# A change to a kernel

A Trainium2 kernel in raw Bass. Each change is traced through the code before it is run; then its result is given, and at the end why.

## The inputs

From the reference program:

~~~python
D_MODEL = 1024
BATCH = 1
SEQ = 512
DEPTH = 2
CHUNK = 64
Q_BLOCK = 128
CONV_K = 4
EPS = 1e-6
GLA_HEADS = 4
GLA_DK = 64
GLA_DV = 128
GLA_QK = GLA_HEADS * GLA_DK
GLA_WIDTH = GLA_HEADS * GLA_DV
GLA_GATE_RANK = 16
GLA_GATE_TEMP = 16.0
DIFF_HEADS = 4
DIFF_DH = 64
DIFF_DV = 2 * DIFF_DH
DIFF_QK = DIFF_HEADS * 2 * DIFF_DH
DIFF_WIDTH = DIFF_HEADS * DIFF_DV
MIX_WIDTH = GLA_WIDTH + DIFF_WIDTH
GLA_CONV_WIDTH = 2 * GLA_QK + GLA_WIDTH
SPLIT_SIZES = (GLA_QK, GLA_QK, GLA_WIDTH, GLA_GATE_RANK, GLA_WIDTH,
               DIFF_QK, DIFF_QK, DIFF_WIDTH, DIFF_WIDTH)
IN_WIDTH = 2 * GLA_QK + 2 * GLA_WIDTH + GLA_GATE_RANK + 2 * DIFF_QK + 2 * DIFF_WIDTH
DEPTH_2 = 1
CHUNK_2 = 128
A_WIDTH = D_MODEL
A_HEADS = 8
A_HEAD_DIM = A_WIDTH // A_HEADS
B_WIDTH = D_MODEL
B_GROUPS = 16
B_GROUP_DIM = B_WIDTH // B_GROUPS
CONV_WIDTH = 3
D_FF = ((8 * D_MODEL // 3 + 127) // 128) * 128
N_IN = 2 * A_WIDTH + 3 * B_WIDTH + 2 * D_MODEL
_drawn_inputs = setup_inputs
def setup_inputs(seed=0):
    out = dict(first_inputs(seed))
    for name, value in second_inputs(seed + 1).items():
        if name != "x":
            out[name + "_2"] = value
    return out
def setup_inputs(seed=0):
    import zlib
    import numpy as np
    out = dict(_drawn_inputs(seed))
    spreads = {}
    factors = {'norm_g': 7.128,
     'w_gk': 3.165,
     'b_gk': 8.0,
     'gla_norm_g': 8.0,
     'qn_g': 8.0,
     'kn_g': 8.0,
     'lam_q1': 5.909,
     'lam_k1': 4.574,
     'lam_q2': 4.798,
     'lam_k2': 6.183,
     'diff_norm_g': 8.0,
     'sgu_norm_2': 200.0,
     'sgu_b_2': 200.0,
     'ffn2_norm_2': 83.912,
     'ffn1_norm_2': 8.0,
     'ffn1_w_in_2': 2.867,
     'ffn1_w_out_2': 2.875,
     'mix_norm_2': 5.925}
    for name, (base, spread) in spreads.items():
        noise = np.random.default_rng([zlib.crc32(name.encode()), seed]).standard_normal(out[name].shape)
        drawn = base * np.exp(spread * noise) if base else spread * noise
        out[name] = __import__('jax').numpy.asarray(drawn.astype(out[name].dtype))
    for name, factor in factors.items():
        out[name] = (out[name] * factor).astype(out[name].dtype)
    return out
~~~

## The kernel

This version passes the check below. Parts that the changes do not touch are left out, as marked.

~~~python
import math
from contextlib import ExitStack
import numpy as np
import concourse.bass as bass
import concourse.mybir as mybir
F32 = mybir.dt.float32
F32R = mybir.dt.float32r
ALU = mybir.AluOpType
ACT = mybir.ActivationFunctionType
AX_X = mybir.AxisListType.X
P = 128
D = 1024
S = 512
KT = D // P
TB = S // P
EPS = 1e-6
LAYERS = 2
CHUNK = 64
NCH = S // CHUNK
HEADS = 4
DK = 64
RANK = 16
CONV_K = 4
GLA_QK = 256
WIDTH = 512
D_FF = 2816
FT = D_FF // P
FH = FT // 2
CW = 16 * P
# ... lines 30 to 32 left out
L_UNITS = L_Q + L_K + L_V + L_CONV + L_Z + L_OUT
# ... lines 34 to 36 left out
FFN_CHUNKS = FT + 2 * KT
UNIT0 = {"layer0": 0, "layer1": L_UNITS, "ffn1": 2 * L_UNITS}
UNIT0["mixer"] = UNIT0["ffn1"] + FFN_UNITS
UNIT0["ffn2"] = UNIT0["mixer"] + M_UNITS
CHUNK0 = {"layer0": 0, "layer1": L_UNITS, "ffn1": 2 * L_UNITS}
# ... lines 42 to 47 stand in the diff
LATE_BUFS = 3
ADA_COLS = 4
def layer_order():
    parts = [("part", stage, j, p) for stage, n in
             (("conv", L_CONV), ("k", L_K), ("q", L_Q), ("v", L_V), ("z", L_Z))
             for j in range(n) for p in range(4)]
    after = {}
# ... lines 55 to 67 left out
    for tb in range(TB):
        put(21 + tb, "turn_v", tb)
    put(25, "k_sums", 1)
    for tb in range(TB):
        put(25 + 2 * tb, "outer", tb)
    put(26, "k_norm")
    for tb in range(TB):
# ... lines 75 to 87 left out
    for tb in range(TB):
# ... lines 89 to 91 left out
    for tb in range(TB):
# ... lines 93 to 99 left out
    for tb in range(TB):
        put(55, "gated_r", 1, tb)
    for tb in range(TB):
# ... lines 103 to 126 left out
def build(nc, ins, out):
    ctx = ExitStack()
    with ctx:
        def sem(name):
            return ctx.enter_context(nc.semaphore(name))
# ... lines 132 to 134 left out
        cursor = [base]
        def at(name, shape, dt, offset):
            n = 4 * int(np.prod(shape[1:]))
            assert offset + n <= top, (name, offset + n, top)
            return nc.alloc_sbuf_tensor_at(name, shape, dt, offset=offset, align_bytes=4)
        def sb(name, shape, dt=F32):
            n = (4 * int(np.prod(shape[1:])) + 31) // 32 * 32
            t = at(name, shape, dt, cursor[0])
# ... lines 143 to 154 stand in the diff
        inchunk = sb("inchunk", [P, 2])
        inhalf = sb("inhalf", [P, 32])
        eps = sb("eps", [P, 3])
        spare = sb("spare", [P, 2])
        sumsq = sb("sumsq", [P, S])
        sq = sb("sq", [P, 2, S])
        tmp = sb("tmp", [P, 2, S])
        diag = sq[:, 1].rearrange("p (b c) -> p b c", b=TB)
        norm_sd = sb("norm_sd", [P, TB])
        norm_r = sb("norm_r", [P, TB])
        mod = sb("mod", [P, LAYERS, 24])
        b_ada = sb("b_ada", [P, LAYERS, 24])
        norm_g = sb("norm_g", [P, LAYERS, KT])
        gains = sb("gains", [P, 4, KT])
# ... lines 169 to 180 left out
        o_g = sb("o_g", [P, LAYERS, 2])
        o_rows = sb("o_rows", [2 * LAYERS, P])
        c_wide = sb("c_wide", [P, KT, 32])
# ... lines 184 to 189 stand in the diff
            t = at(name, shape, dt, cursor[0])
            cursor[0] += n
            return t
# ... lines 193 to 199 stand in the diff
        k_tok = place("k_tok", [P, TB, WIDTH])
        at_kf = cursor[0]
        kf = place("kf", [P, HEADS, S])
        at_v = cursor[0]
        v = place("v", [P, TB, WIDTH])
        at_zg = cursor[0]
        zg = place("zg", [P, TB, 2 * WIDTH])
        at_p = cursor[0]
        prob = place("prob", [P, 2, S])
        attn_t = place("attn_t", [P, 2, S])
# ... lines 210 to 215 stand in the diff
        smax = place("smax", [P, 2, 2])
        nbias = place("nbias", [P, 2, 2])
        zs = place("zs", [P, 2, 2])
        rz = place("rz", [P, TB, 2])
        share = place("share", [P, 2, 1])
        ss_o = place("ss_o", [P, 2, TB, HEADS])
# ... lines 222 to 228 stand in the diff
        soft = k_sq
        wr = at("wr", [P, KT, P], F32R, at_p)
        o_gla = at("o_gla", [P, TB, WIDTH], F32, at_conv + 4 * S * 4)
# ... lines 232 to 239 stand in the diff
        gate = place("gate", [P, 2, S])
        r_bc = place("r_bc", [P, S])
        cursor[0] = arena
        at_v2 = cursor[0]
        v2 = place("v2", [P, TB, D])
# ... lines 245 to 248 left out
        al = place("al", [P, KT, S], F32R)
        at_m = cursor[0]
        cv = place("cv", [P, KT, S])
        bh = at("bh", [P, KT, S], F32R, at_m)
        at_ml = cursor[0]
# ... lines 254 to 269 stand in the diff
        x_in = sem("x_in")
        c_in = sem("c_in")
        mod_in = sem("mod_in")
        mod_ready = sem("mod_ready")
        xn_ready = sem("xn_ready")
# ... lines 275 to 298 left out
        sq_used = sem("sq_used")
        sumsq_ready = sem("sumsq_ready")
# ... lines 301 to 303 left out
        norm_bc = sem("norm_bc")
        tmp_ready = sem("tmp_ready")
        high_ready = sem("high_ready")
        low_ready = sem("low_ready")
# ... lines 308 to 364 left out
        sgu_mm = sem("sgu_mm")
        sgu_free = sem("sgu_free")
        m_sig = sem("m_sig")
# ... lines 368 to 373 stand in the diff
                            ("sgb", 2 * 8), ("merge", 8), ("norm4", 8), ("ffn2", FT)):
            SPLIT0[name] = n
            n += count
        block = ctx.enter_context(nc.Block())
        segments = []
# ... lines 379 to 383 left out
        CHUNKS = sum(count for _, count, _ in segments)
# ... lines 385 to 391 left out
        def _(sp):
            sp.dma_start(c_col[:], ins["c_col"]).then_inc(c_in, 16)
            sp.dma_start(x[:], ins["x_t"]).then_inc(x_in, 16)
            for k in range(KT):
                sp.dma_start(ada_w[k][:], ins["w_ada"][0, k, :, 0:2 * D]).then_inc(ada_landed[k], 16)
                if k in (0, 5):
                    u = k // 5
                    sp.dma_start(raw[u][:], ins["layer0_stream"][u]).then_inc(raw_landed[u], 16)
            def load_pair(dram, size, i, chunk):
                for u in range(2):
                    sp.wait_ge(half_split, i * 2 + (chunk + u - 1))
                    sp.wait_ge(w_ready, i * 2 + (chunk + u - 1))
                    sp.dma_start(raw[u][:, 0:size], dram[i * 2 + u]).then_inc(raw_landed[u], 16)
            chunk = 2
            for n, (dram, count, size) in enumerate(segments):
# ... lines 407 to 409 left out
                else:
                    runs = ((0, count),)
                for c0, c1 in runs:
# ... lines 413 to 422 stand in the diff
            nc.gpsimd.memset(ident[:], 0.0).then_inc(pool_step, 1)
            nc.gpsimd.memset(later[:], 1.0 / 16).then_inc(pool_step, 1)
            nc.gpsimd.memset(glr[:], 1.0).then_inc(pool_step, 1)
            nc.gpsimd.memset(c_wide[:], 0.0).then_inc(pool_step, 1)
            pool.wait_ge(pool_step, 5)
            nc.gpsimd.affine_select(out=ident[:], in_=ident[:], compare_op=ALU.not_equal, fill=1.0, base=0,
# ... lines 429 to 446 stand in the diff
        def _(act):
            def small_loads():
                act.dma_start(b_ada[:], ins["b_ada"]).then_inc(mod_in, 16)
# ... lines 450 to 456 left out
                for half in range(2):
                    act.dma_start(wgk[half * RANK:(half + 1) * RANK], ins["w_gk"]).then_inc(small_in, 16)
# ... lines 459 to 461 left out
            def link(ins_):
                chain[0] += 1
                ins_.then_inc(act_step, 1)
                act.wait_ge(act_step, chain[0])
            def take_high(chunk, i=0):
                if isinstance(i, int) and chunk >= CHUNKS:
                    return
                u = chunk % 2
                act.wait_ge(raw_landed[u], i * 16 + (16 * (chunk // 2) + 16))
                nc.scalar.activation(wh[u][:], raw[u][:], ACT.Copy).then_inc(w_high, 1)
# ... lines 472 to 485 left out
            def squares(n, ms=range(KT)):
                for m in ms:
# ... lines 488 to 492 left out
                    if at_ >= 2:
                        act.wait_ge(sq_used, at_ - 1)
                    nc.scalar.activation(sq[:, m % 2], x[:, m], ACT.Square).then_inc(sq_ready, 1)
            def raw_high(n, gain, m):
# ... lines 497 to 502 stand in the diff
                        raw_high(n, gain, m)
                    squares(n, (m,))
                for j in range(count):
# ... lines 506 to 511 stand in the diff
                        take_high(chunk + j + 2)
                        both(2 * j + 1)
            def norm(n, splits=True):
                first = (0, CHUNK0["layer1"], CHUNK0["ffn1"], CHUNK0["mixer"], CHUNK0["ffn2"], CHUNKS)[n]
                if not splits:
                    take_high(first + 1)
                act.wait_ge(norm_ss, n + 1)
                nc.scalar.activation(norm_sd[:], ps[:, 6, 0:TB], ACT.Sqrt, bias=eps[:, 0:1],
                                     scale=1.0 / D).then_inc(norm_root, 1)
                if n == 0:
                    take_high(first)
                    take_high(first + 1)
                    act.wait_ge(ada_rows, 1)
                    nc.scalar.activation(tmp[:, 0], ps[:, 4], ACT.Copy).then_inc(rows_copied, 1)
                    act.wait_ge(mod_ready, 1)
                    for k in range(KT):
                        act.wait_ge(xn_ready, k + 1)
                        nc.scalar.activation(xh[:, k], xn[:, k], ACT.Identity, bias=mod[:, 0, k:k + 1],
                                             scale=mod[:, 0, 8 + k:9 + k]).then_inc(high_ready, 1)
                    act.wait_ge(lam_ready, 1)
# ... lines 532 to 540 stand in the diff
                nc.scalar.activation(dst, tmp[:, k % 2], ACT.Copy).then_inc(high_ready, 1)
            act.wait_ge(consts, N_CONST)
            squares(0)
            small_loads()
            for l in range(LAYERS):
                unit0 = UNIT0[f"layer{l}"]
                norm(l)
                def empty(stage, j, t):
                    unit = unit0 + PART0[stage] + j
                    u = unit % 2
                    act.wait_ge(tile_done, 2 * unit + t + 1)
# ... lines 552 to 572 left out
                def exps(s):
# ... lines 574 to 578 left out
                    for m, dst in enumerate((prob[:, s % 2, 0:n], ps[:, b + 1, 0:n])):
                        nc.scalar.activation(dst, ps[:, b + m, 0:n], ACT.Exp,
                                             bias=nbias[:, s % 2, m:m + 1],
                                             scale=r_qk[:, 1, qb, 2 * h + m:2 * h + m + 1],
# ... lines 583 to 590 left out
                def copy_o(s):
                    qb, h, _ = step(s)
# ... lines 593 to 595 left out
                for stage, *at_ in ORDER:
# ... lines 597 to 653 left out
                    elif stage == "q_norm":
# ... lines 655 to 659 left out
                        nc.scalar.activation(sd_o[:, 0], ss_o[:, 0], ACT.Sqrt, bias=eps[:, 1:2],
                                             scale=1.0 / P).then_inc(o_root, 1)
# ... lines 662 to 684 left out
                    elif stage == "diff_root":
                        nc.scalar.activation(spare[:, 0:1], eps[:, 0:1], ACT.Sqrt)
                        act.wait_ge(o_var, 2 * l + 2)
                        nc.scalar.activation(sd_o[:, 1], ss_o[:, 1], ACT.Sqrt, bias=eps[:, 0:1],
                                             scale=1.0 / P).then_inc(o_root, 1)
# ... lines 690 to 698 left out
            def ffn(name, n, late, next_gain=None):
                norm(n, splits=not late)
                if late:
                    act.wait_ge(norm_bc, n + 1)
                    nc.scalar.activation(r_bc[:], ps[:, 7], ACT.Copy).then_inc(r_copied, 1)
                unit, chunk = UNIT0[name], CHUNK0[name]
                split = SPLIT0[name]
                gate0 = 0 if name == "ffn1" else FT
                with act.Fori(0, FT // 2) as i:
                    for u in range(2):
                        if late:
                            act.wait_ge(gate_scaled, i * 2 + (gate0 + u + 1))
                            nc.scalar.activation(gate[:, u], gate[:, u], ACT.Silu).then_inc(ff_gate, 1)
                        else:
                            act.wait_ge(tile_done, i * 4 + (2 * unit + 2 * u + 1))
                            act.wait_ge(tmp_ready, i * 2 + (split + u - 1))
                            nc.scalar.activation(gate[:, u], ps[:, 2 * u], ACT.Silu).then_inc(ff_gate, 1)
                        act.wait_ge(tile_done, i * 4 + (2 * unit + 2 * u + 2))
                        take_high(chunk + 2 + u, i)
                        act.wait_ge(tmp_ready, i * 2 + (split + u + 1))
                        nc.scalar.activation(fh[:, bass.ds(i * 2 + u, 1)], tmp[:, u:u + 1], ACT.Copy
                                             ).then_inc(high_ready, 1)
# ... lines 721 to 726 stand in the diff
                        act.wait_ge(tile_done, 2 * (unit + m + 1))
# ... lines 728 to 735 stand in the diff
            ffn("ffn1", 2, True, gains[:, 1])
            norm(3, splits=False)
            unit, chunk = UNIT0["mixer"], CHUNK0["mixer"]
            act.wait_ge(diag_ready, 4)
            for j in range(M_V):
# ... lines 741 to 744 left out
                for t in range(2):
                    act.wait_ge(tile_done, 2 * unit + 2 * j + t + 1)
# ... lines 747 to 758 left out
            with act.Fori(0, M_U // 2) as i:
                for u in range(2):
                    for t in range(2):
                        act.wait_ge(tile_done, i * 4 + (2 * unit + 2 * u + t + 1))
# ... lines 763 to 772 left out
            with act.Fori(0, M_CX // 2) as i:
                for u in range(2):
                    act.wait_ge(tile_done, i * 4 + (2 * unit + 2 * u + 1))
                    act.wait_ge(m_prod, i * 2 + (u + 1))
                    nc.scalar.activation(gc[:, u], ps[:, 2 * u], ACT.Copy).then_inc(m_gc, 1)
                    act.wait_ge(tile_done, i * 4 + (2 * unit + 2 * u + 2))
# ... lines 779 to 781 left out
            for m in range(KT):
                high("sgb", 2 * m, ah[:, m])
                if m % 2:
                    act.wait_ge(tile_done, 2 * (unit + m // 2 + 1))
# ... lines 786 to 789 left out
            for j in range(KT):
                for t in range(2):
                    act.wait_ge(tile_done, 2 * unit + 4 * j + t + 1)
# ... lines 793 to 798 left out
                act.sem_inc(banks_free[0], 2)
                act.wait_ge(tile_done, 2 * unit + 4 * j + 4)
                take_high(chunk + 2 * j + 3)
                high("merge", j, mh[:, j])
            unit += M_MERGE
# ... lines 804 to 810 stand in the diff
                (w0, w1), (x0, x1) = wt, xk
                nc.tensor.matmul(bank_ap, w0, x0, start=first, stop=False)
                nc.tensor.matmul(bank_ap, w0, x1, start=False, stop=False)
                return nc.tensor.matmul(bank_ap, w1, x0, start=False, stop=last)
            def claim(i, unit, u):
                pe.wait_ge(banks_free[u], i * 2 + (unit + 2))
            def half_ready(i, chunk, u, half):
                pe.wait_ge(w_ready if half else half_split, i * 2 + (chunk + u + 1))
# ... lines 819 to 826 left out
            def feature_tile(u, t, moving):
                for k in range(KT):
                    cols = slice((t * KT + k) * P, (t * KT + k + 1) * P)
                    last = products(ps[:, 2 * u + t], (wh[u][:, cols], wl[u][:, cols]),
                                    (moving[0][:, k], moving[1][:, k]), k == 0, k == KT - 1)
                last.then_inc(tile_done, 1)
            def token_block(u, tb, bank):
                cols = slice(tb * P, tb * P + P)
# ... lines 835 to 849 left out
            def first_feature_unit(unit, chunk, moving, low0, sums_of=None):
                claim(0, unit, 0)
                chunk_ready(0, chunk, 0)
                for k in range(KT):
# ... lines 854 to 856 left out
                    for t in range(2):
                        cols = slice((t * KT + k) * P, (t * KT + k + 1) * P)
# ... lines 859 to 862 left out
            def first_token_unit(unit, chunk, u, low0=None, sums_of=None):
                claim(0, unit - u, u)
                chunk_ready(0, chunk - u, u)
                for k in range(KT):
# ... lines 867 to 871 left out
                    for tb in range(TB):
                        cols = slice(tb * P, tb * P + P)
# ... lines 874 to 898 left out
            def late_tile(n):
                k, buf, half = n % KT, n % LATE_BUFS, n // KT
                loads = [len(LATE_SETS[i // KT]) for i in range(n + 1) if i % LATE_BUFS == buf]
                pe.wait_ge(late_landed[buf], 16 * sum(loads))
                if k == 0 and half:
                    pe.wait_ge(late_rows, half)
# ... lines 905 to 921 left out
            def norm_sums(n, between=()):
                pe.wait_ge(sumsq_ready, n + 1)
                for tb in range(TB):
                    nc.tensor.matmul(ps[:, 6, tb:tb + 1], sumsq[:, tb * P:tb * P + P], ones[:, 0:1],
                                     start=(tb == 0), stop=False)
                gate_tiles(between)
                pe.wait_ge(sq_ready, (n + 1) * KT)
                for tb in range(TB):
# ... lines 930 to 935 stand in the diff
                                 stop=True).then_inc(norm_bc, 1)
            def norm(n):
                norm_sums(n)
                norm_spread(n)
            pe.wait_ge(consts, N_CONST)
            for l in range(LAYERS):
# ... lines 942 to 959 left out
                def part(stage, j, p):
                    unit = unit0 + PART0[stage] + j
                    u, t, half = unit % 2, p // 2, p % 2
# ... lines 963 to 968 left out
                    if stage in ("conv", "q"):
                        if half == 0:
                            half_ready(0, unit, 0, t)
                        for k in range(half * KT // 2, (half + 1) * KT // 2):
                            cols = slice((t * KT + k) * P, (t * KT + k + 1) * P)
# ... lines 974 to 989 left out
                def first_out(u, t, ks):
                    for k in ks:
                        cols = slice((t * KT + k) * P, (t * KT + k + 1) * P)
# ... lines 993 to 1017 left out
                def pv(s):
                    qb, h, _ = step(s)
# ... lines 1020 to 1198 left out
            def ffn(name, n, late):
# ... lines 1200 to 1212 left out
                def output_tile(i, m, low0=None):
                    claim(i, unit, m)
                    for half in range(2):
                        pe.wait_ge(half_split, i * 4 + (chunk + 2 * m + half + 1))
                        pe.wait_ge(w_ready, i * 4 + (chunk + 2 * m + half + 1))
                        for kk in range(FH):
                            k = half * FH + kk
                            if low0 is not None:
                                pe.wait_ge(low_ready, low0 + k + 1)
                            cols = slice(kk * P, kk * P + P)
                            last = products(ps[:, 2 * m], (wh[half][:, cols], wl[half][:, cols]),
                                            (fh[:, k], fl[:, k]), k == 0, k == FT - 1)
                        if half == 0:
                            last.then_inc(half_used, 1)
# ... lines 1227 to 1235 stand in the diff
            norm_spread(3)
            token_unit(0, unit, chunk, 1)
            token_unit(1, unit, chunk, 0)
            first_token_unit(unit + 3, chunk + 3, 1)
# ... lines 1240 to 1267 left out
            pe.wait_ge(low_ready, SPLIT0["sgb"] + 2 * KT)
# ... lines 1269 to 1275 left out
            first_feature_unit(unit, chunk, (mh, ml), SPLIT0["merge"])
            feature_unit(0, unit, chunk, 1, merged)
            with pe.Fori(1, M_OUT // 2) as i:
# ... lines 1279 to 1285 stand in the diff
            def link(ins_):
                chain[0] = chain[0] + 1
                ins_.then_inc(dve_step, 1)
                dve.wait_ge(dve_step, chain[0])
            def low(name, k, dst, hi):
                at_ = SPLIT0[name] + k
                dve.wait_ge(high_ready, at_ + 1)
                nc.vector.tensor_tensor(dst, tmp[:, k % 2], hi.bitcast(F32), ALU.subtract).then_inc(low_ready, 1)
            def tmp_free(name, k):
                at_ = SPLIT0[name] + k
                if at_ >= 2:
                    dve.wait_ge(low_ready, at_ - 1)
            def add_square(n, m):
# ... lines 1299 to 1302 left out
                else:
                    dve.wait_ge(sq_used, at_)
                    ins_ = nc.vector.tensor_tensor(sumsq[:], sumsq[:], sq[:, m % 2], ALU.add)
                ins_.then_inc(sq_used, 1)
                if m == KT - 2:
                    dve.wait_ge(sq_used, at_ + 1)
                    dve.sem_inc(sumsq_ready, 1)
            def norm_head(n):
                dve.wait_ge(norm_root, n + 1)
                dve.sem_inc(sq_used, 1)
                link(nc.vector.reciprocal(norm_r[:], norm_sd[:]))
                nc.vector.tensor_tensor(diag, ident[:].unsqueeze(1).to_broadcast([P, TB, P]),
                                        norm_r[:].unsqueeze(2).to_broadcast([P, TB, P]), ALU.mult
                                        ).then_inc(diag_ready, 1)
            def norm(n, gain, shift=None):
                if n:
                    norm_head(n)
# ... lines 1320 to 1330 stand in the diff
                                                       scalar=gain[:, k:k + 1], in1=ps[:, 7],
                                                       op0=ALU.mult, op1=ALU.mult).then_inc(tmp_ready, 1)
                    else:
                        link(nc.vector.tensor_tensor(tmp[:, k % 2], x[:, k], ps[:, 7], ALU.mult))
                        nc.vector.tensor_scalar(tmp[:, k % 2], tmp[:, k % 2], gain[:, k:k + 1],
                                                shift[:, k:k + 1], ALU.mult, ALU.add).then_inc(tmp_ready, 1)
                    if k:
# ... lines 1338 to 1343 stand in the diff
                    dve.sem_inc(tmp_ready, 1)
            def raw_low(n, gain, m):
                dve.wait_ge(high_ready, SPLIT0[f"norm{n}"] + m + 1)
                nc.vector.scalar_tensor_tensor(out=xl[:, m], in0=x[:, m], scalar=gain[:, m:m + 1],
                                               in1=xh[:, m].bitcast(F32), op0=ALU.mult, op1=ALU.subtract
                                               ).then_inc(low_ready, 1)
            def residual(n, unit, scale_of, whole_unit, late=False, gain=None):
                for m in range(KT):
                    j, t = (m, 0) if whole_unit else (m // 2, m % 2)
                    u = j % 2
                    if m:
# ... lines 1355 to 1360 stand in the diff
                        y_in = gate[:, m % 2]
                        link(nc.vector.tensor_tensor(y_in, ps[:, 2 * u + t], r_bc[:], ALU.mult))
                    nc.vector.scalar_tensor_tensor(out=x[:, m], in0=y_in, scalar=scale_of(m),
                                                   in1=x[:, m], op0=ALU.mult, op1=ALU.add
                                                   ).then_inc(x_ready, 1)
                    dve.wait_ge(x_ready, (n - 1) * KT + m + 1)
                    dve.sem_inc(banks_free[u], 2 if whole_unit else 1)
# ... lines 1368 to 1370 left out
            for u in range(2):
                dve.sem_inc(banks_free[u], 2)
# ... lines 1373 to 1379 left out
            for i, value in enumerate((EPS, 64 * EPS, 1.0)):
                nc.vector.memset(eps[:, i:i + 1], value).then_inc(consts, 1)
# ... lines 1382 to 1384 left out
            def modulation(l, mod_part, sums):
                blocks = sums.shape[1]
# ... lines 1387 to 1413 left out
            dve.wait_ge(norm_bc, 1)
# ... lines 1415 to 1419 left out
            dve.sem_inc(mod_ready, 1)
            dve.wait_ge(xn_ready, KT)
            for k in range(KT):
                if k >= 2:
                    dve.wait_ge(low_ready, k - 1)
                nc.vector.tensor_scalar(tmp[:, k % 2], xn[:, k], mod[:, 0, 8 + k:9 + k], mod[:, 0, k:k + 1],
                                        ALU.mult, ALU.add).then_inc(tmp_ready, 1)
                if k:
                    dve.wait_ge(tmp_ready, k)
                    first_low(k - 1)
            dve.wait_ge(tmp_ready, KT)
# ... lines 1431 to 1437 left out
            dve.wait_ge(dve_step, chain[0])
            rank_weights(0)
            link(nc.vector.tensor_scalar(qkg[:], qkg[:], DK ** -0.5, None, ALU.mult))
            nc.vector.tensor_reduce(lam_s[:], lam_p[:], AX_X, ALU.add).then_inc(lam_ready, 1)
# ... lines 1442 to 1448 stand in the diff
                    for ll in range(LAYERS):
                        link(nc.vector.scalar_tensor_tensor(out=neglam[:, ll:ll + 1], in0=lam_e[:, ll, 1:2],
                                                            scalar=-lam_init(ll), in1=lam_e[:, ll, 0:1],
                                                            op0=ALU.add, op1=ALU.subtract))
# ... lines 1453 to 1495 left out
                for stage, *at_ in ORDER:
# ... lines 1497 to 1562 left out
                    elif stage == "q_squares":
# ... lines 1564 to 1568 left out
                        half = q[:, at_[0][0]:at_[0][1] + 1]
# ... lines 1570 to 1619 left out
                residual(l + 1, unit0 + L_UNITS - L_OUT, lambda m: mod[:, l, 16 + m:17 + m], False,
                         gain=gains[:, 0] if l == LAYERS - 1 else None)
            def ffn(name, n, gain, late=False, next_gain=None):
# ... lines 1623 to 1627 left out
                unit, split = UNIT0[name], SPLIT0[name]
# ... lines 1629 to 1689 left out
            for m in range(KT):
# ... lines 1691 to 1696 left out
                dve.sem_inc(sgu_free, 1)
                nc.vector.tensor_tensor(tmp[:, 0], tmp[:, 0], u2[:, m], ALU.mult).then_inc(tmp_ready, 1)
                u, t = m // 2 % 2, m % 2
                dve.wait_ge(tile_done, 2 * (unit + m // 2) + t + 1)
                tmp_free("sgb", 2 * m + 1)
                nc.vector.tensor_tensor(tmp[:, 1], ps[:, 2 * u + t], cv[:, m], ALU.mult
                                        ).then_inc(tmp_ready, 1)
                dve.wait_ge(tmp_ready, SPLIT0["sgb"] + 2 * m + 2)
                dve.sem_inc(banks_free[u], 1)
# ... lines 1706 to 1708 left out
            for j in range(KT):
                dve.wait_ge(m_sig, 2 * j + 2)
                dve.wait_ge(tile_done, 2 * unit + 4 * j + 4)
# ... lines 1712 to 1714 left out
                dve.sem_inc(banks_free[1], 2)
                nc.vector.tensor_tensor(tmp[:, j % 2], gc[:, 0], gc[:, 1], ALU.add).then_inc(tmp_ready, 1)
                dve.wait_ge(tmp_ready, SPLIT0["merge"] + j + 1)
                dve.sem_inc(m_sig_used, 2)
                low("merge", j, ml[:, j], mh[:, j])
# ... lines 1720 to 1726 stand in the diff
    n = a.shape[1] // P
    both = np.stack([_tiles(a).reshape(P, KT, n, P), _tiles(b).reshape(P, KT, n, P)])
    return both.transpose(3, 1, 0, 2, 4).reshape(n, P, CW)
# ... lines 1730 to 1742 left out
def kernel(x, c, w_ada, b_ada, norm_g, w_in, conv_w, w_gk, b_gk, gla_norm_g, qn_g, kn_g, lam_q1, lam_k1,
# ... lines 1744 to 1766 left out
    at, cols = 0, {}
    for name, n in (("gq", 256), ("gk", 256), ("gv", 512), ("lr", RANK), ("gz", 512), ("dq", 512),
                    ("dk", 512), ("dv", 512), ("dz", 512)):
        cols[name] = slice(at, at + n)
# ... lines 1771 to 1793 left out
~~~

## The check

Each version is built for the chip and then run in the instruction-level simulator with its race detector on. The run must end, and the outputs must be finite and agree with the reference within bounds. A version can fail by a data race, a semaphore race, a deadlock, NaN or inf, wrong values, a read of memory that it has not written, or a refusal by the build. The simulator fills memory that was never written with NaN and refuses most reads of bytes that still belong to an earlier tile. The race detector takes semaphore waits and drains, with what follows from them, as order. Queue order serves between TensorE's matmuls and transposes, except in the row-tile case below; on another engine it does not order a compute instruction's write after an earlier compute instruction's read, whatever the distance. It also counts as data races, when nothing orders them, two engines on one PSUM bank and 32-partition quadrant, reads included; two matmuls from different row tiles of one tiling mode into one bank and quadrant; and two Pool instructions in which different Q7 cores both read or both write the same 16 partitions, the cores being counted from each operand's start partition. A wait on an engine's compute instruction covers its earlier compute instructions. Most reads of SBUF or PSUM bytes last written under another tensor's name are refused, padding included.

## Change 1, to the kernel above

~~~diff
--- before.py
+++ after.py
@@ -42,6 +42,8 @@
 CHUNK0["mixer"] = CHUNK0["ffn1"] + FFN_CHUNKS
 CHUNK0["ffn2"] = CHUNK0["mixer"] + M_UNITS
 STEPS = HEADS * TB
+ALIGN = 2048
+HALF = S // 2
 LATE_SETS = (((0, 2 * D, 2 * D + D), (1, 0, D)), ((1, D, 2 * D),))
 LATE_COLS = (2 * D, D)
 ADA_LATE = len(LATE_SETS) * KT
@@ -143,12 +145,6 @@
             cursor[0] += n
             return t
         ps = ctx.enter_context(nc.psum_tensor("ps", [P, 8, 512], F32))
-        x = sb("x", [P, KT, S])
-        xh = sb("xh", [P, KT, S], F32R)
-        xl = sb("xl", [P, KT, S], F32R)
-        raw = [sb(f"raw{u}", [P, CW]) for u in range(2)]
-        wh = [sb(f"wh{u}", [P, CW], F32R) for u in range(2)]
-        wl = [sb(f"wl{u}", [P, CW], F32R) for u in range(2)]
         ones = sb("ones", [P, P])
         ident = sb("ident", [P, P])
         later = sb("later", [P, P])
@@ -184,6 +180,14 @@
         wgk = sb("wgk", [2 * RANK + 1, LAYERS, GLA_QK])
         glr = sb("glr", [2 * RANK + 1, S])
         wr_raw = sb("wr_raw", [P, LAYERS, KT, RANK])
+        cursor[0] = (cursor[0] + ALIGN - 1) // ALIGN * ALIGN
+        x = sb("x", [P, KT, S])
+        at_xh = cursor[0]
+        xh = sb("xh", [P, KT, S], F32R)
+        xl = sb("xl", [P, KT, S], F32R)
+        raw = [sb(f"raw{u}", [P, CW]) for u in range(2)]
+        wh = [sb(f"wh{u}", [P, CW], F32R) for u in range(2)]
+        wl = [sb(f"wl{u}", [P, CW], F32R) for u in range(2)]
         arena = cursor[0]
         def place(name, shape, dt=F32):
             n = (4 * int(np.prod(shape[1:])) + 31) // 32 * 32
@@ -193,7 +197,6 @@
         ada_w = [place(f"ada_w{k}", [P, 2 * D]) for k in range(KT)]
         xn = place("xn", [P, KT, S])
         cursor[0] = arena
-        u_in = place("u_in", [P, KT, S + CONV_K - 1])
         at_conv = cursor[0]
         conv = place("conv", [P, KT, S])
         q = place("q", [P, HEADS, S])
@@ -210,6 +213,8 @@
         k_sq = place("k_sq", [P, TB, 256])
         at_od = cursor[0]
         o_diff = place("o_diff", [P, TB, WIDTH])
+        at_u = cursor[0]
+        u_in = place("u_in", [P, KT, S + CONV_K - 1])
         ss_k = place("ss_k", [P, TB, 8])
         r_qk = place("r_qk", [P, 2, TB, 8])
         nrq = place("nrq", [P, TB, 8])
@@ -222,7 +227,7 @@
         sd_o = place("sd_o", [P, 2, TB, HEADS])
         r_o = place("r_o", [P, 2, TB, HEADS])
         aend = place("aend", [P, 2, NCH])
-        states = at("states", [P, NCH, 2, 256], F32, arena)
+        states = at("states", [P, NCH, 2, 256], F32, at_u)
         log_a = at("log_a", [P, TB, 256], F32, at_kf)
         decay = at("decay", [P, TB, 256], F32, at_kf + 4096)
         gv = at("gv", [P, TB, WIDTH], F32, at_p)
@@ -232,8 +237,8 @@
         o = (o_gla, o_diff)
         ada_late = [at(f"ada_late{n}", [P, 2 * D], F32, (at_zg, at_zg + 8 * D, at_v)[n]) for n in range(LATE_BUFS)]
         gate_w = [at(f"gate_w{j}", [P, 2, D], F32, (at_zg, at_zg + 8 * D, at_v, at_kf)[j]) for j in range(4)]
-        mix_h = [at(f"mix_h{g}", [P, HEADS, S], F32R, (arena, at_conv + KT * S * 4)[g]) for g in range(2)]
-        mix_l = [at(f"mix_l{g}", [P, HEADS, S], F32R, (arena + HEADS * S * 4, at_conv + 12 * S * 4)[g]) for g in range(2)]
+        mix_h = [at(f"mix_h{g}", [P, HEADS, S], F32R, (at_u, at_conv + KT * S * 4)[g]) for g in range(2)]
+        mix_l = [at(f"mix_l{g}", [P, HEADS, S], F32R, (at_u + HEADS * S * 4, at_conv + 12 * S * 4)[g]) for g in range(2)]
         cursor[0] = arena
         fh = place("fh", [P, FT, S], F32R)
         fl = place("fl", [P, FT, S], F32R)
@@ -254,16 +259,18 @@
         ml = place("ml", [P, KT, S], F32R)
         ws_t = at("ws_t", [P, KT, P], F32, at_ml)
         bs = at("bs", [P, KT, P], F32, at_ml + 4096)
-        v2_sq = at("v2_sq", [P, D], F32, at_ml + 8192)
-        ss_v = at("ss_v", [P, 3, TB], F32, at_ml + 12288)
+        v2_sq = at("v2_sq", [P, D], F32, at_m)
+        ss_v = at("ss_v", [P, 3, TB], F32, at_ml + 12544)
         gc = place("gc", [P, 2, S])
-        tpad = place("tpad", [P, 2, S + 2])
-        y = at("y", [P, KT, S], F32, arena)
+        tpad = at("tpad", [P, 2, S + 2], F32, at_ml + 8192)
+        y = at("y", [P, KT, S], F32, at_xh)
         raw_landed = [sem(f"raw_landed{u}") for u in range(2)]
         w_high = sem("w_high")
         w_ready = sem("w_ready")
         half_split = sem("half_split")
         half_used = sem("half_used")
+        seam_half = sem("seam_half")
+        seam_tmp = sem("seam_tmp")
         tile_done = sem("tile_done")
         banks_free = [sem(f"banks_free{u}") for u in range(2)]
         small_in = sem("small_in")
@@ -368,6 +375,12 @@
         m_sig_used = sem("m_sig_used")
         y_ready = sem("y_ready")
         y_out = sem("y_out")
+        end_x = sem("end_x")
+        end_sq = sem("end_sq")
+        end_ss = sem("end_ss")
+        end_root = sem("end_root")
+        end_diag = sem("end_diag")
+        end_bc = sem("end_bc")
         SPLIT0 = {}
         n = 0
         for name, count in (("norm0", 8), ("norm1", 8), ("norm2", 8), ("ffn1", FT), ("norm3", 8), ("norm3b", 8),
@@ -413,10 +426,12 @@
                     with sp.Fori(0, (c1 - c0) // 2) as i:
                         load_pair(dram[c0:c1], size, i, chunk)
                     chunk += c1 - c0
-            for k in range(KT):
-                sp.wait_ge(y_ready, k + 1)
-                sp.dma_start(out[:, k], y[:, k]).then_inc(y_out, 16)
-            sp.wait_ge(y_out, 16 * KT)
+            sp.wait_ge(y_ready, KT)
+            sp.dma_start(out[:, :, 0:HALF], y[:, :, 0:HALF]).then_inc(y_out, 16)
+            for k in range(0, KT, 2):
+                sp.wait_ge(y_ready, KT + k + 2)
+                sp.dma_start(out[:, k:k + 2, HALF:S], y[:, k:k + 2, HALF:S]).then_inc(y_out, 16)
+            sp.wait_ge(y_out, 16 * (1 + KT // 2))
         @block.gpsimd
         def _(pool):
             nc.gpsimd.memset(ones[:], 1.0).then_inc(pool_step, 1)
@@ -429,18 +444,24 @@
                                     pattern=[[-1, P]], channel_multiplier=1).then_inc(pool_step, 1)
             nc.gpsimd.affine_select(out=later[:], in_=later[:], compare_op=ALU.is_gt, fill=0.0, base=0,
                                     pattern=[[-1, P]], channel_multiplier=1).then_inc(pool_step, 1)
-            def split(size, i, chunk, u):
-                pool.wait_ge(w_high, i * 2 + (chunk + u + 1))
+            def split(size, i, chunk, u, halves=False):
+                if not halves:
+                    pool.wait_ge(w_high, i * 2 + (chunk + u + 1))
                 for half in range(2):
+                    if halves:
+                        pool.wait_ge(seam_half, half + 1)
                     cols = slice(half * size // 2, (half + 1) * size // 2)
                     last = nc.gpsimd.tensor_tensor(wl[u][:, cols], raw[u][:, cols], wh[u][:, cols].bitcast(F32),
                                                    ALU.subtract)
                     last.then_inc(half_split if half == 0 else w_ready, 1)
             chunk = 0
-            for _, count, size in segments:
-                with pool.Fori(0, count // 2) as i:
+            for n, (_, count, size) in enumerate(segments):
+                if n == 1:
                     for u in range(2):
-                        split(size, i, chunk, u)
+                        split(size, 0, chunk, u, halves=(u == 1))
+                with pool.Fori(1 if n == 1 else 0, count // 2) as i:
+                    for u in range(2):
+                        split(size, i, chunk - (n > 0), u)
                 chunk += count
         N_CONST = 10
         @block.scalar
@@ -497,6 +518,10 @@
                 act.wait_ge(x_ready, (n - 1) * KT + m + 1)
                 nc.scalar.activation(xh[:, m], x[:, m], ACT.Copy, scale=gain[:, m:m + 1]
                                      ).then_inc(high_ready, 1)
+            def seam_high(chunk, half):
+                u, cols = chunk % 2, slice(half * CW // 2, (half + 1) * CW // 2)
+                act.wait_ge(raw_landed[u], 16 * (chunk // 2) + 16)
+                nc.scalar.activation(wh[u][:, cols], raw[u][:, cols], ACT.Copy).then_inc(seam_half, 1)
             def output_squares(n, unit, chunk, count, gain=None):
                 def both(m):
                     if gain is not None:
@@ -506,6 +531,10 @@
                     both(2 * j)
                     if j == count - 1:
                         nc.scalar.activation(spare[:, 0:1], eps[:, 0:1], ACT.Sqrt)
+                        if n == 1:
+                            for half in range(2):
+                                act.wait_ge(tile_done, 2 * (unit + j) + half + 1)
+                                seam_high(chunk + j + 2, half)
                         both(2 * j + 1)
                     act.wait_ge(tile_done, 2 * (unit + j + 1))
                     if j < count - 1:
@@ -532,9 +561,14 @@
                     nc.scalar.activation(lam_e[:], lam_s[:], ACT.Exp).then_inc(lam_exp, 1)
                     return
                 if splits:
-                    take_high(first + 1)
                     for k in range(KT):
-                        high(f"norm{n}", k, xh[:, k])
+                        shifted = sq[:, k % 2], ACT.Identity
+                        scale_of = dict(bias=mod[:, n, k:k + 1], scale=mod[:, n, 8 + k:9 + k])
+                        act.wait_ge(xn_ready, KT + k + 1)
+                        nc.scalar.activation(xh[:, k], *shifted, **scale_of).then_inc(high_ready, 1)
+                        if k >= 2:
+                            act.wait_ge(low_ready, SPLIT0[f"norm{n}"] + k - 1)
+                        nc.scalar.activation(tmp[:, k % 2], *shifted, **scale_of).then_inc(seam_tmp, 1)
             def high(name, k, dst):
                 at_ = SPLIT0[name] + k
                 act.wait_ge(tmp_ready, at_ + 1)
@@ -721,6 +755,9 @@
                 unit += FT
                 chunk += FT
                 for m in range(KT):
+                    if next_gain is None and m == KT - 1:
+                        nc.scalar.activation(spare[:, 0:1], eps[:, 0:1], ACT.Sqrt)
+                        return
                     act.wait_ge(half_used, (0 if name == "ffn1" else KT) + m + 1)
                     take_high(chunk + 2 * m + 2)
                     if m < KT - 1:
@@ -728,8 +765,6 @@
                         take_high(chunk + 2 * m + 3)
                     if next_gain is not None:
                         raw_high(n + 1, next_gain, m)
-                    elif m == KT - 1:
-                        nc.scalar.activation(spare[:, 0:1], eps[:, 0:1], ACT.Sqrt)
                     squares(n + 1, (m,))
                     if m == KT - 1:
                         act.wait_ge(tile_done, 2 * (unit + m + 1))
@@ -804,7 +839,14 @@
             chunk += M_MERGE
             output_squares(4, unit, chunk, M_OUT, gains[:, 2])
             ffn("ffn2", 4, True)
-            norm(5, splits=False)
+            act.wait_ge(sq_used, 6 * KT - 2)
+            for c in range(2):
+                toks = slice(c * HALF, c * HALF + HALF)
+                act.wait_ge(end_x, c + 1)
+                nc.scalar.activation(sq[:, 1, toks], x[:, KT - 1, toks], ACT.Square).then_inc(end_sq, 1)
+                act.wait_ge(end_ss, c + 1)
+                nc.scalar.activation(norm_sd[:, 2 * c:2 * c + 2], ps[:, 6, 2 * c:2 * c + 2], ACT.Sqrt, bias=eps[:, 0:1],
+                                     scale=1.0 / D).then_inc(end_root, 1)
         @block.tensor
         def _(pe):
             def products(bank_ap, wt, xk, first, last):
@@ -930,6 +972,20 @@
                     last = nc.tensor.matmul(ps[:, 6, tb:tb + 1], sq[:, 1, tb * P:tb * P + P], ones[:, 0:1],
                                             start=False, stop=(tb == TB - 1))
                 last.then_inc(norm_ss, 1)
+            def end_sums(c):
+                pe.wait_ge(sumsq_ready, 6)
+                pe.wait_ge(end_sq, c + 1)
+                if c:
+                    pe.wait_ge(end_root, c)
+                for tb in (2 * c, 2 * c + 1):
+                    cols = slice(tb * P, tb * P + P)
+                    nc.tensor.matmul(ps[:, 6, tb:tb + 1], sumsq[:, cols], ones[:, 0:1], start=True, stop=False)
+                    last = nc.tensor.matmul(ps[:, 6, tb:tb + 1], sq[:, 1, cols], ones[:, 0:1], start=False, stop=True)
+                last.then_inc(end_ss, 1)
+            def end_spread(c):
+                pe.wait_ge(end_diag, c + 1)
+                nc.tensor.matmul(ps[:, (7, 5)[c], 0:HALF], ones[:], sq[:, 1, c * HALF:c * HALF + HALF],
+                                 start=True, stop=True).then_inc(end_bc, 1)
             def norm_spread(n):
                 pe.wait_ge(diag_ready, n + 1)
                 nc.tensor.matmul(ps[:, 7], ones[:], sq[:, 1], start=True,
@@ -1227,9 +1283,31 @@
                     last.then_inc(tile_done, 2)
                 output_tile(0, 0, low0=SPLIT0[name])
                 output_tile(0, 1)
-                with pe.Fori(1, KT // 2) as i:
+                if name == "ffn1":
+                    with pe.Fori(1, KT // 2) as i:
+                        for m in range(2):
+                            output_tile(i, m)
+                    return
+                with pe.Fori(1, KT // 2 - 1) as i:
                     for m in range(2):
                         output_tile(i, m)
+                output_tile(KT // 2 - 1, 0)
+                claim(KT // 2 - 1, unit, 1)
+                for c in range(2):
+                    toks = slice(c * HALF, c * HALF + HALF)
+                    for half in range(2):
+                        for kk in range(FH):
+                            if c and kk == 6:
+                                (end_sums if half == 0 else end_spread)(0)
+                            if c == 0 and kk == 0:
+                                pe.wait_ge(half_split, chunk + 2 * KT - 1 + half)
+                                pe.wait_ge(w_ready, chunk + 2 * KT - 1 + half)
+                            k, cols = half * FH + kk, slice(kk * P, kk * P + P)
+                            last = products(ps[:, 2 + c, 0:HALF], (wh[half][:, cols], wl[half][:, cols]),
+                                            (fh[:, k, toks], fl[:, k, toks]), k == 0, k == FT - 1)
+                    last.then_inc(tile_done, 1)
+                end_sums(1)
+                end_spread(1)
             ffn("ffn1", 2, True)
             unit, chunk = UNIT0["mixer"], CHUNK0["mixer"]
             first_token_unit(unit, chunk, 0, SPLIT0["norm3"], 3)
@@ -1279,7 +1357,6 @@
                 for u in range(2):
                     feature_unit(i, unit, chunk, u, merged)
             ffn("ffn2", 4, True)
-            norm(5)
         @block.vector
         def _(dve):
             chain = [0]
@@ -1320,11 +1397,6 @@
                 dve.wait_ge(norm_bc, n + 1)
                 for k in range(KT):
                     name = f"norm{n}"
-                    if n == 5:
-                        nc.vector.scalar_tensor_tensor(out=y[:, k], in0=x[:, k], scalar=gain[:, k:k + 1],
-                                                       in1=ps[:, 7], op0=ALU.mult, op1=ALU.mult
-                                                       ).then_inc(y_ready, 1)
-                        continue
                     tmp_free(name, k)
                     if shift is None:
                         nc.vector.scalar_tensor_tensor(out=tmp[:, k % 2], in0=x[:, k],
@@ -1338,6 +1410,20 @@
                         low(name, k - 1, xl[:, k - 1], xh[:, k - 1])
                 if n < 5:
                     low(f"norm{n}", KT - 1, xl[:, KT - 1], xh[:, KT - 1])
+            def shifted_norm(n):
+                norm_head(n)
+                dve.wait_ge(norm_bc, n + 1)
+                for k in range(KT + 1):
+                    if k < KT:
+                        if k >= 2:
+                            dve.wait_ge(seam_tmp, k - 1)
+                        nc.vector.tensor_tensor(sq[:, k % 2], x[:, k], ps[:, 7], ALU.mult).then_inc(xn_ready, 1)
+                    if k:
+                        dve.wait_ge(seam_tmp, k)
+                        low(f"norm{n}", k - 1, xl[:, k - 1], xh[:, k - 1])
+                for k in range(KT):
+                    dve.wait_ge(low_ready, SPLIT0[f"norm{n}"] + k + 1)
+                    dve.sem_inc(tmp_ready, 1)
             def raw_done(name):
                 for k in range(KT):
                     dve.wait_ge(low_ready, SPLIT0[name] + k + 1)
@@ -1355,6 +1441,8 @@
                         add_square(n, m - 1)
                         if gain is not None:
                             raw_low(n, gain, m - 1)
+                    if n == 5 and m == KT - 1:
+                        return
                     dve.wait_ge(tile_done, 2 * (unit + j) + (2 if whole_unit else t + 1))
                     y_in = ps[:, 2 * u + t]
                     if late:
@@ -1442,7 +1530,7 @@
             for l in range(LAYERS):
                 unit0 = UNIT0[f"layer{l}"]
                 if l:
-                    norm(l, mod[:, l, 8:16], mod[:, l, 0:8])
+                    shifted_norm(l)
                 conv_zeros()
                 if l == 0:
                     dve.wait_ge(lam_exp, 1)
@@ -1720,7 +1808,25 @@
             unit += M_MERGE
             residual(4, unit, lambda m: 1.0, False, gain=gains[:, 2])
             ffn("ffn2", 4, gains[:, 2], True)
-            norm(5, gains[:, 3])
+            unit = UNIT0["ffn2"] + FT + KT - 1
+            for c in range(2):
+                toks = slice(c * HALF, c * HALF + HALF)
+                dve.wait_ge(tile_done, 2 * unit + c + 1)
+                link(nc.vector.tensor_tensor(gate[:, 1, toks], ps[:, 2 + c, 0:HALF], r_bc[:, toks], ALU.mult))
+                nc.vector.scalar_tensor_tensor(out=x[:, KT - 1, toks], in0=gate[:, 1, toks], scalar=0.5,
+                                               in1=x[:, KT - 1, toks], op0=ALU.mult, op1=ALU.add).then_inc(end_x, 1)
+                dve.wait_ge(end_root, c + 1)
+                blocks = slice(2 * c, 2 * c + 2)
+                link(nc.vector.reciprocal(norm_r[:, blocks], norm_sd[:, blocks]))
+                nc.vector.tensor_tensor(diag[:, blocks], ident[:].unsqueeze(1).to_broadcast([P, 2, P]),
+                                        norm_r[:, blocks].unsqueeze(2).to_broadcast([P, 2, P]), ALU.mult
+                                        ).then_inc(end_diag, 1)
+                dve.wait_ge(end_bc, c + 1)
+                dve.wait_ge(end_x, c + 1)
+                for k in range(KT):
+                    nc.vector.scalar_tensor_tensor(out=y[:, k, toks], in0=x[:, k, toks], scalar=gains[:, 3, k:k + 1],
+                                                   in1=ps[:, (7, 5)[c], 0:HALF], op0=ALU.mult, op1=ALU.mult
+                                                   ).then_inc(y_ready, 1)
 def _tiles(w):
     return w.reshape(-1, P, w.shape[-1]).transpose(1, 0, 2)
 def _feature_chunks(a, b):
~~~

### Trace

1. Hunks in order.
- Constants ALIGN, HALF.
- `x`, `xh`, `xl`, `raw`, `wh`, `wl` move behind the small tensors, with rounding to 2048. `u_in` moves behind `o_diff`; `states`, `mix_h[0]`, `mix_l[0]` follow to `at_u`.
- `v2_sq` moves to `at_m`, `ss_v` to `at_ml+12544`, `tpad` to `at_ml+8192`, `y` to `at_xh`.
- New semaphores `seam_half`, `seam_tmp`, `end_*`.
- SP stores a half of all tiles, then four pairs.
- Pool splits the second chunk of segment 1 by halves and shifts later `w_high` waits by one.
- ACT: `seam_high`, new norm 1, early return in ffn2, final half loops.
- PE: `end_sums`, `end_spread`, last ffn2 tile in banks 2 and 3, bank 6, banks 7 and 5.
- DVE: `shifted_norm`, early return in `residual`, two-half ending.

2. Layer arena, bytes from `arena`: conv 0, q 16384, k_tok 24576, kf 32768, v 40960, zg 49152, prob 65536, attn_t 69632, k_sq 73728, o_diff 77824, u_in 86016 to 102496. `states` takes 8*2*256*4 = 16384, and `mix_h[0]` plus `mix_l[0]` take 16384; both fit in u_in's 16480. The aliases keep the same relation to `u_in` as before. Rounding costs under 2 KiB and `tpad` no longer adds 4112 to the mixer arena. Part of the mixer layout is left out, so the total cannot be formed.

3. The xn region is 65536 to 81920, so `wr` at `at_p` now lies on xn[:, 0:2]. Can `rank_weights(0)` hit a live xn? ACT reads xn before each `high_ready`; `first_low` is left out, but DVE's own reads are covered by `dve.wait_ge(tmp_ready, KT)`, and the low parts need ACT's xh. `rank_weights(0)` follows. Could `wr` have been filled earlier and now be covered by xn? `prob` and `gv` share `at_p` in each layer, so `wr` has to be rewritten per layer anyway. The inside of `rank_weights` is left out.

4. Mixer aliases. `tpad` is 2*514*4 = 4112, ending at `at_ml+12304`, below `ss_v` at 12544. `ws_t` and `bs` end at 8192. ml is written only by `low("merge", ...)`, after the `M_CX` and sgb phases. `v2_sq` covers cv[:, 0:2]; the V part stands before the CX part, and DVE has to meet `m_gc` work from ACT. The lines that write `v2_sq` and the pads of `tpad` are left out. `tpad` can now lie over ffn1's `gate`, so early pads would be lost; its former place most likely lay over the layer's small tensors, which already forces a late fill. This stays a residual risk.

5. Seam weights. For the last output unit, j = count-1, chunk+j+2 is the second chunk of layer 1, u = 1. Half 0 is columns 0:1024, read by tile t=0; ACT waits `tile_done` 2*(unit+j)+1. Half 1 waits one more. This protects both `wh` and, through `seam_half`, Pool's `wl` writes. `raw_landed[1]` needs 16*(chunk//2)+16, the same formula as `take_high`. Does Pool's count hold? Chunk L_UNITS is met at `w_high` L_UNITS+1. Chunk L_UNITS+1 gives no `w_high`. For i=1, u=0, chunk L_UNITS+2 waits 2+(L_UNITS-1+1) = L_UNITS+2, exactly its own increment. Later segments subtract one too. The removed `take_high(first + 1)` was this chunk, and only n=1 has `splits` true past norm 0.

6. Norm 1. DVE writes sq[:, 1], which holds `diag`, after `norm_bc`, so PE has read it; sq[:, 0] was consumed by `add_square` m=6, awaited there. k=0: `xn_ready` becomes 9, ACT waits KT+1 = 9. k=2: DVE waits `seam_tmp` 1, meaning ACT finished both reads of sq[:, 0]; ACT waits `low_ready` SPLIT0+1 before tmp[:, 0], meaning low(0) is done. k=8: DVE waits `seam_tmp` 8 and does low(7). No cycle: low(k-1) depends only on ACT work k-1. `high_ready` gains 8, `low_ready` 8, and `tmp_ready` 8 by the closing loop. ACT now reads mod[:, 1] written by DVE; `xn_ready`, a later DVE instruction, covers that. PE's old reads of xh are covered by `norm_bc` through DVE.

7. ACT later writes sq[:, 0] in `squares(2)` after its own read at k=6. Queue order would not serve, but `x_ready` from DVE follows DVE's `seam_tmp` waits, so the read is ordered.

8. ffn2 output on PE. Tiles 0 and 1, then i=1,2, then `output_tile(3, 0)` give tiles 0 to 6. The last tile waits `half_split` chunk+15 and chunk+16; `output_tile` with i=3, m=1 gives 12+chunk+2+half+1, the same numbers. ACT takes those chunks at m=6, before it returns at m=7. `half_used` of tile 7 is missing, and its only waiter, at m=7, is gone. The full `wh` and `wl` remain for c=1, since no load follows. `tile_done` rises by one per half, and DVE waits 2*unit+1 and 2*unit+2.

9. Is sq[:, 1] free for the final squares? Norms 0 to 4 give 40 `sq_used`; m=5 brings 46 = 6*KT-2. `residual` returns after `add_square(5, 6)`, which also raises `sumsq_ready` to 6. ACT's first square touches columns 0:256, the second 256:512. DVE's diag for c overwrites the same columns only after `end_root`, hence after `end_ss`, after PE's reads.

10. Could the end wait in a circle? PE finishes bank 2, signals, then does six k steps of c=1 before `end_sums(0)`. That needs `end_sq` 1: ACT needs `end_x` 1, DVE needs only tile c=0. `end_spread(0)` needs `end_diag` 1, which needs `end_root` 1. DVE then waits `end_bc` 1, given inside c=1, and only afterwards tile c=1. `end_sums(1)` waits `end_root` 1 and `end_sq` 2; ACT gets `end_x` 2 after DVE's first y loop. All advance.

11. PSUM at the end: DVE reads bank 2 while PE writes 3. ACT reads bank 6 columns 0:2, and PE returns to bank 6 only after `end_root` 1. The Trainium skill's PSUM page says a starting matmul clears bits, not data, over the bank; each column's two-matmul group closes before the next start, so the sums survive. DVE reads bank 7 in c=0 while PE writes 3, 6 or 5. The `r_bc` read of bank 7 by ACT precedes `end_root`. Each DVE instruction has one PSUM tensor input.

12. `y` over xh: last PE reads of xh belong to the gate and up units, earlier than the `tile_done` DVE waited for. PE's running c=1 reads fh and fl, not xh. DVE's gate write for m=7 follows m=5's awaited `x_ready`. The y loop waits `end_x`. SP waits `y_ready` 8, then 10, 12, 14, 16; five stores give 80, equal to 16*(1+4). Intermediate values of `y_out` are never awaited.

13. The factor 0.5 matches a half-step FFN; `scale_of` for ffn2 is left out, so this is open but plausible. Weighing: no printed line shows a fault. The riskiest new access is the final reuse of sq[:, 1] by ACT, PE and DVE, closed by `act.wait_ge(sq_used, 6 * KT - 2)` and `dve.wait_ge(end_root, c + 1)`. If a fault exists, the moved `tpad` or `v2_sq` is its likeliest place. The forecast is a pass.

Verdict before the run: it passes the check (chance of passing: 79 in 100).

### Result

The version passed the check. It also gave the right result on a Trainium2 chip.

## Why change 1 passed

A near version deadlocked:

~~~text
DeadlockException: Deadlock detected!
simulate(): machine quiescent with 44 timeline(s) still parked — deadlock:
  core 0 I-1507: parked on SemWait { wait: SyncWait { sync_type: semaphore, id: 155, ant_name: Some("norm_ss"), wait_mode: sem_ge_imm, wait_value: Some(3), wait_reg: None }, receive_overhead_ns: 8 }
  core 0 I-346: parked on SemWait { wait: SyncWait { sync_type: semaphore, id: 104, ant_name: Some("half_split"), wait_mode: sem_ge_reg, wait_value: None, wait_reg: Some("SP_tmp_343") }, receive_overhead_ns: 0 }
[cut]
~~~

From that version to this one:

~~~diff
--- before.py
+++ after.py
@@ -1440,8 +1440,8 @@
                     if m:
                         add_square(n, m - 1)
+                        if gain is not None:
+                            raw_low(n, gain, m - 1)
                     if n == 5 and m == KT - 1:
                         return
-                        if gain is not None:
-                            raw_low(n, gain, m - 1)
                     dve.wait_ge(tile_done, 2 * (unit + j) + (2 if whole_unit else t + 1))
                     y_in = ps[:, 2 * u + t]
~~~

The easiest place to break was the early exit added to `residual`. `if n == 5 and m == KT - 1: return` must stand after the per-tile work for m-1 and must not swallow it.

Here `add_square(n, m - 1)` and `if gain is not None: raw_low(n, gain, m - 1)` both precede the exit. They run on every trip with m above 0. Only n = 5, which passes no gain, leaves early.

In the near version `raw_low` sat below `return` in the same block, so no call ever reached it. `raw_low` writes `xl[:, m]` and raises `low_ready` for the residuals with a gain, first n = 2 (`gain=gains[:, 0]` in the last layer). Tiles 0 to 6 then gave no `low_ready`. The message shows a wait for `norm_ss` 3, which is ACT's `act.wait_ge(norm_ss, n + 1)` at n = 2. PE raises it only in `norm_sums`, and before that it likely waits on `low_ready`. SP's parked `half_split` wait is likely downstream. The rule comes from the code: a wait needs its increments.

The new ending also holds: the wait for `sq_used` 46 frees `sq[:, 1]`, and `end_root`, `end_diag` and `end_bc` hand each half on in turn. The chip run was right too.

The trace in hindsight. The passing outcome was reached by sound checks, but the place that the near version broke was hardly tested. Step 9 notes that "`residual` returns after `add_square(5, 6)`"; no step checks that `raw_low` stays outside the exit. Steps 8 to 10 decided the forecast, and their counts recount correctly: chunk+15 and chunk+16, 46, and the circle of `end_*` waits.

Step 11 is false in "DVE reads bank 7 in c=0 while PE writes 3, 6 or 5": then only bank 3 can be written, since `end_sums(1)` needs `end_sq` 2, which needs `end_x` 2, issued after that y loop. The conclusion stands. Step 2 is slightly off in "`tpad` no longer adds 4112": `place` rounds sizes up to a multiple of 32, so the former `tpad` added 4128 bytes. Nothing rests on it.

Steps 3, 4 and 13 rested on left-out lines, and step 4's "most likely lay over the layer's small tensors" was a guess. The result settles `wr`, `tpad`, `v2_sq` and the factor 0.5 for this version.

To carry over. When an early return is added to a helper shared by several stages, check that every statement after it in the same block is still reached by the other callers, and that each semaphore increment those statements give still arrives.
